# A change to a kernel

A Trainium2 kernel in raw Bass. Each change is traced through the code before it is run; then its result is given, and at the end why.

## The inputs

From the reference program:

~~~python
D_MODEL = 1024
BATCH = 1
SEQ = 1024
DEPTH = 1
DEC_BATCH = 8
DEC_SEQ = 16
PAST_LEN = 512
CHUNK = 64
N_META = 16
EPS = 1e-6
POOL_GROUPS = 4
POOL_WINDOWS = (2, 4, 8, 16)
POOL_GROUP_DIM = D_MODEL // POOL_GROUPS
POOL_WIDTH = POOL_GROUPS * POOL_GROUP_DIM
POOL_STATE = max(POOL_WINDOWS) - 1
N_HEADS = 8
N_KV_HEADS = 2
HEAD_DIM = D_MODEL // N_HEADS
KV_REP = N_HEADS // N_KV_HEADS
Q_WIDTH = N_HEADS * HEAD_DIM
KV_WIDTH = N_KV_HEADS * HEAD_DIM
N_IDX_HEADS = 4
IDX_DIM = 64
IDX_TOPK = 256
IDX_W_SCALE = (N_IDX_HEADS * IDX_DIM) ** -0.5
ATTN_SCALE = HEAD_DIM ** -0.5
QUERY_BLOCK = 128
ROPE_THETA = 500000.0
ROT_FRACTION = 4
IN_WIDTHS = (POOL_WIDTH, Q_WIDTH, KV_WIDTH, KV_WIDTH, N_IDX_HEADS * IDX_DIM, IDX_DIM, N_IDX_HEADS, D_MODEL, D_MODEL)
SPLIT_POINTS = tuple(int(s) for s in np.cumsum(IN_WIDTHS)[:-1])
IN_WIDTH = sum(IN_WIDTHS)
N_EXPERT_GROUPS = 4
EXPERTS_PER_GROUP = 8
N_EXPERTS = N_EXPERT_GROUPS * EXPERTS_PER_GROUP
EXPERT_TOPK = 2
def setup_inputs(seed: int = 0) -> dict:
    key = jax.random.key(seed)
    ks = jax.random.split(key, 22)
    def nrm(k, shape, scale=1.0):
        return jax.random.normal(k, shape, jnp.float32) * scale
    return {
        'x_prompt': nrm(ks[0], (BATCH, SEQ, D_MODEL)),
        'x_sample': nrm(ks[1], (DEC_BATCH, DEC_SEQ, D_MODEL)),
        'cache_k': nrm(ks[2], (DEPTH, DEC_BATCH, N_META + PAST_LEN, N_KV_HEADS, HEAD_DIM)),
        'cache_v': nrm(ks[3], (DEPTH, DEC_BATCH, N_META + PAST_LEN, N_KV_HEADS, HEAD_DIM)),
        'cache_idx_k': nrm(ks[4], (DEPTH, DEC_BATCH, N_META + PAST_LEN, IDX_DIM)),
        'state_pool': nrm(ks[5], (DEPTH, DEC_BATCH, POOL_STATE, POOL_WIDTH)),
        'meta_tokens': nrm(ks[6], (N_META, D_MODEL)),
        'norm_mix_g': 1.0 + nrm(ks[7], (DEPTH, D_MODEL), 0.01),
        'norm_ffn_g': 1.0 + nrm(ks[8], (DEPTH, D_MODEL), 0.01),
        'norm_final_g': 1.0 + nrm(ks[9], (D_MODEL,), 0.01),
        'w_in': nrm(ks[10], (DEPTH, D_MODEL, IN_WIDTH), D_MODEL ** -0.5),
        'w_pool': nrm(ks[11], (DEPTH, POOL_GROUPS, POOL_GROUP_DIM, POOL_GROUP_DIM), POOL_GROUP_DIM ** -0.5),
        'pool_scale': 1.0 + nrm(ks[12], (DEPTH, POOL_WIDTH), 0.01),
        'w_attn_out': nrm(ks[13], (DEPTH, Q_WIDTH, D_MODEL), Q_WIDTH ** -0.5),
        'w_out': nrm(ks[14], (DEPTH, D_MODEL, D_MODEL), D_MODEL ** -0.5),
        'w_router_group': nrm(ks[15], (DEPTH, D_MODEL, N_EXPERT_GROUPS), D_MODEL ** -0.5),
        'b_router_group': nrm(ks[16], (DEPTH, N_EXPERT_GROUPS), 0.01),
        'w_router_expert': nrm(ks[17], (DEPTH, D_MODEL, N_EXPERTS), D_MODEL ** -0.5),
        'b_router_expert': nrm(ks[18], (DEPTH, N_EXPERTS), 0.01),
        'w_expert_gate': nrm(ks[19], (DEPTH, N_EXPERTS, D_MODEL, D_EXPERT), D_MODEL ** -0.5),
        'w_expert_up': nrm(ks[20], (DEPTH, N_EXPERTS, D_MODEL, D_EXPERT), D_MODEL ** -0.5),
        'w_expert_down': nrm(ks[21], (DEPTH, N_EXPERTS, D_EXPERT, D_MODEL), D_EXPERT ** -0.5),
    }
def setup_inputs(seed=0):
    import zlib
    import numpy as np
    out = dict(_drawn_inputs(seed))
    spreads = {}
    factors = {}
    for name, (base, spread) in spreads.items():
        noise = np.random.default_rng([zlib.crc32(name.encode()), seed]).standard_normal(out[name].shape)
        drawn = base * np.exp(spread * noise) if base else spread * noise
        out[name] = jnp.asarray(drawn.astype(out[name].dtype))
    for name, factor in factors.items():
        out[name] = (out[name] * factor).astype(out[name].dtype)
    return out
~~~

## The kernel

This version passes the check below. Parts that the changes do not touch are left out, as marked.

~~~python
import math
from contextlib import ExitStack
import numpy as np
import concourse.bass as bass
from concourse import mybir
F32 = mybir.dt.float32
F32R = mybir.dt.float32r
BF16 = mybir.dt.bfloat16
I32 = mybir.dt.int32
U32 = mybir.dt.uint32
ALU = mybir.AluOpType
ACT = mybir.ActivationFunctionType
AX = mybir.AxisListType
P = 128
D = 1024
KD = D // P
# ... lines 17 to 22 left out
NT = NPT + 1
COLS = META + SEQ + DEC_B * DEC_S
TOK = COLS - META
# ... lines 26 to 35 left out
POOL_STATE = 15
C_Z, C_Q, C_KV, C_IDX, C_GA, C_GB = 0, 1024, 2048, 2560, 2884, 3908
# ... lines 38 to 43 stand in the diff
MASKED = -3.0e38
TAKEN = -3.4e38
# ... lines 46 to 56 left out
def build(nc, a):
    ctx = ExitStack()
    with ctx:
        def sb(name, shape, dt=F32):
            return ctx.enter_context(nc.sbuf_tensor(name, shape, dt))
        def sem(name):
            return ctx.enter_context(nc.semaphore(name))
        def sems(name, n):
            return [sem(f"{name}{i}") for i in range(n)]
# ... lines 66 to 125 left out
        with ExitStack() as index_stage:
            index_stage.enter_context(nc.sbuf_tensor("h_and_high_first", [P, 2 * KD * COLS + 2 * KD * 256], F32))
            idx_stage = index_stage.enter_context(nc.sbuf_tensor("index_stage", [P, 4, 1, IDXW], F32))
        with ExitStack() as slots_h:
            for q in range(1, 3):
                e_rest[q] = slots_h.enter_context(nc.sbuf_tensor(f"expert_rest{q}", [P, 2, KD, P], F32R))
                slots_h.enter_context(nc.sbuf_tensor(f"down_of_slot{q}", [P, D], F32))
            rowsT_lo = slots_h.enter_context(nc.sbuf_tensor("rowsT_lo", [P, 2, KD, P], F32R))
        RH = sb("region_h", [P, 9344])
        with ExitStack() as out_weights_lo:
            w_out_lo = out_weights_lo.enter_context(nc.sbuf_tensor("w_out_lo", [P, KD, D], F32R))
        e_high = [None] * 2
        with ExitStack() as expert_parts:
            expert_parts.enter_context(nc.sbuf_tensor("gathered_first", [P, 3072], F32))
# ... lines 140 to 145 stand in the diff
        with ExitStack() as merged:
            merged.enter_context(nc.sbuf_tensor("slot_first", [P, 4096], F32))
            m_hi = [merged.enter_context(nc.sbuf_tensor(f"merged_hi{q}", [P, KD, P], F32R)) for q in range(2)]
            m_lo = [merged.enter_context(nc.sbuf_tensor(f"merged_lo{q}", [P, KD, P], F32R)) for q in range(2)]
        with ExitStack() as slots_w:
            for q in (0, 3):
                e_rest[q] = slots_w.enter_context(nc.sbuf_tensor(f"expert_rest{q}", [P, 2, KD, P], F32R))
                slots_w.enter_context(nc.sbuf_tensor(f"down_of_slot{q}", [P, D], F32))
            e_high[0] = slots_w.enter_context(nc.sbuf_tensor("expert_high0", [P, 2, KD, P], F32R))
        with ExitStack() as first_group:
# ... lines 156 to 161 left out
        RW = sb("region_w", [P, 8192])
        def view(r, off, *dims):
            n = int(np.prod(dims))
            v = r[:, off:off + n]
            if len(dims) == 2:
                v = v.rearrange("p (a b) -> p a b", a=dims[0])
            if len(dims) == 3:
                v = v.rearrange("p (a b c) -> p a b c", a=dims[0], b=dims[1])
            return v
        sm_at = [0]
        def sm(*dims):
            off = sm_at[0]
            sm_at[0] += int(np.prod(dims))
            assert sm_at[0] <= 510
            return view(small, off, *dims)
# ... lines 177 to 180 left out
        iota4 = consts[:, K_I4:K_I4 + NG]
        siota = consts[:, K_SI:K_SI + 1]
        overthr = consts[:, K_THR:K_THR + OVER_J]
        repb = cbf[:, 0:8 * P].rearrange("p (b m) -> p b m", b=8)
        upper = cbf[:, 8 * P:9 * P]
# ... lines 186 to 192 stand in the diff
        mx1 = sm(8)
        nmx = sm(8)
        rsum = sm(8)
        rinv = sm(8)
        m8 = sm(2, 8)
        tnrm = sm(NT + 1, 2)
        fnrm = sm(NT, 2)
        mhalf = sm(1)
        vjunk = sm(1)
        eps_col = sm(1)
        froot = sm(NT + 1, 1)
        pjunk = sm(3)
# ... lines 205 to 258 left out
        PB = [view(RT, 1520, REP, 1040), view(RT, 5680, REP, 1040)]
        PB_FIRST = [RW[:, 4096 + 1040 * r:4096 + 1040 * (r + 1)] for r in range(3)] + [RW[:, 0:1040]]
        PT = view(RT, 9840, 3, 512)
# ... lines 262 to 267 left out
        wao_raw = [RK[:, 7168 - 3072 * q:7168 - 3072 * q + D].rearrange("p (k n) -> p k n", k=KD) for q in range(3)]
        mT = view(RH, 0, NT, KD, P)
        wout = view(RT, 0, KD, D)
        sB = view(RT, 8192, 2, TOK)
# ... lines 272 to 279 stand in the diff
        NSLOT = len(eslot)
        def e_gate(s):
# ... lines 282 to 286 left out
        hg = view(RT, 0, 3, D)
        hgT = view(RT, 3072, 2, KD, P)
        silu = view(RT, 5120, 2, P)
        actT = view(RT, 5376, 2, P)
        act_rows = view(RT, 10752, 2, P)
        ysb = view(RT, 5632, 3, D)
        y2 = [view(RW, 2048 * i, 2, D) for i in range(4)] + [view(RT, 8704, 2, D)] + [view(RQ, 2048 * i, 2, D) for i in range(4)]
# ... lines 294 to 304 left out
        r_lg = rtile(40)
# ... lines 306 to 320 left out
        r_rb = rtile(NE)
# ... lines 322 to 330 left out
        onehots = rtile(NT + 1, NE, dt=BF16)
        a_bf = rtile(NT, NE, dt=BF16)
# ... lines 333 to 338 left out
        bank = [ctx.enter_context(nc.psum_tensor(f"bank{i}", [P, 512], F32)) for i in range(8)]
        uA_d = nc.dram_tensor("gated_pool_scratch", (KD, P, TOK), F32, kind="Internal").ap()
        sB_d = nc.dram_tensor("gate_b_scratch", (KD, P, TOK), F32, kind="Internal").ap()
        h2_d = nc.dram_tensor("ffn_input_scratch", (TOK, D), F32, kind="Internal").ap()
# ... lines 343 to 461 left out
        x_in = sems("token_rows_in", NX)
        g1_in = sem("gmix_in")
        const_in = sem("const_in")
        late_in = sem("late_const_in")
# ... lines 466 to 468 left out
        stage_in = sems("w_stage_in", 4)
        idx_in = sems("index_weights_or_rows_in", 4)
# ... lines 471 to 481 left out
        wao_in = sems("w_attn_out_in", 3)
        wao_high = sem("late_w_high")
        wao_low = sem("late_w_rest")
        wp_in = sems("w_pool_in", 2)
# ... lines 486 to 491 left out
        nat_out = sems("nat_out", 6)
# ... lines 493 to 501 left out
        st_in = sems("pool_state_in", 2)
        win_done = sem("windows_done")
        pool_out = sems("pool_rows_out", 2)
        u_done = sem("gated_pool_done")
        u_out = sems("gated_pool_out", 2)
        sb_out = sems("gate_b_out", 2)
        kb_in = sems("cache_in", 3)
# ... lines 509 to 522 left out
        mu_in = sems("gated_pool_in", 2)
        sbi_in = sems("gate_b_in", 2)
# ... lines 525 to 529 left out
        m_high = sem("merged_high")
        m_low = sem("merged_rest")
        o7_done = sem("out_proj_done")
# ... lines 533 to 542 stand in the diff
        eexp_in = sem("expert_exp_wanted")
        eexp_done = sem("expert_exp_done")
# ... lines 545 to 556 left out
        ew_in = sems("expert_weights_in", NSLOT)
        hg_in = sems("rows_gathered", 3)
# ... lines 559 to 569 left out
        y_out = sems("y_out", 3)
# ... lines 571 to 588 left out
        def _(sp):
# ... lines 590 to 656 left out
            def load_x2(t):
                sp.dma_start(x2[:, t, :], a["xa"][META + P * t:META + P * (t + 1), :]).then_inc(tile_in[t], 16)
# ... lines 659 to 686 left out
            sp.dma_start(gffn, a["gffn"]).then_inc(g2_in, 16)
# ... lines 688 to 698 left out
            for t in range(NT - 1):
                if t in (3, 6):
# ... lines 701 to 708 stand in the diff
            sp.wait_ge(hg_in[0], 16)
            for e in range(5, NSLOT):
# ... lines 711 to 727 left out
            for t in range(NT):
                sp.wait_ge(fin_ready, t + 1)
                dst = a["o_y"][t * P:(t + 1) * P, :] if t < NPT else a["o_ys"]
                sp.dma_start(dst, x2[:, t, :]).then_inc(fin_out, 16)
# ... lines 732 to 738 left out
        def _(pe):
# ... lines 740 to 847 left out
            pe.wait_ge(ix_low, len(LOW_AT))
            pe.wait_ge(kic_in, 16)
# ... lines 850 to 856 stand in the diff
                pe.wait_ge(wp_in[g % 2], 16 * (g // 2 + 1))
                for cc in range(2):
# ... lines 859 to 878 left out
            def qk(x, r, m):
# ... lines 880 to 903 left out
                else:
# ... lines 905 to 908 left out
                    mm(b[:, 0:c1 - c0], repb[:, i, :], sbias[:, c0:c1], start=True, stop=False,
                       skip_group_check=True)
# ... lines 911 to 924 left out
            def p_values(x, j):
# ... lines 926 to 932 left out
                if j == nb - 1:
                    mm(out[:, :].rearrange("p (r t) -> p r t", r=REP)[:, :, CHUNK:P], values, PTC,
                       start=False, stop=True, skip_group_check=True).then_inc(a_o, 1)
# ... lines 936 to 949 left out
            def s_values(x):
# ... lines 951 to 955 left out
                for gg in range(KVH):
                    for j in range(5):
                        src = PT[:, t % 3, j * P:(j + 1) * P] if j < 4 else PT[:, (t + 1) % 3, 0:P]
                        last = mm(ob[:, 64 * gg:64 * gg + 64], v[:, j, gg * HD:(gg + 1) * HD],
                                  src[:, 64 * gg:64 * gg + 64], start=(j == 0), stop=(j == 4),
                                  skip_group_check=True)
# ... lines 962 to 1006 left out
            def out_half(t, hf, k0, k1):
                u = 2 * t + hf
                bk, cs = bank[4 + hf][:, :], slice(hf * 512, (hf + 1) * 512)
                hi, lo = m_hi[t % 2], m_lo[t % 2]
                if k0 == 0 and u >= 2:
                    pe.wait_ge(x2_ready, u - 1)
                for k in range(k0, k1):
                    mm(bk, hi[:, k, :], w_out_hi[:, k, cs], start=(k == 0), stop=False, skip_group_check=True)
                    mm(bk, hi[:, k, :], w_out_lo[:, k, cs], start=False, stop=False, skip_group_check=True)
                    last = mm(bk, lo[:, k, :], w_out_hi[:, k, cs], start=False, stop=(k == KD - 1), skip_group_check=True)
                if k1 == KD:
                    last.then_inc(o7_done, 1)
            def out_half_first(hf):
                bk, cs = bank[4 + hf][:, :], slice(hf * 512, (hf + 1) * 512)
                for k in range(KD):
                    pe.wait_ge(wao_high, KD * (1 + hf) + k + 1)
                    mm(bk, m_hi[0][:, k, :], w_out_hi[:, k, cs], start=(k == 0), stop=False, skip_group_check=True)
                pe.wait_ge(m_low, 1)
                for k in range(KD):
                    mm(bk, m_lo[0][:, k, :], w_out_hi[:, k, cs], start=False, stop=False, skip_group_check=True)
                for k in range(KD):
                    pe.wait_ge(wao_low, KD * (1 + hf) + k + 1)
                    last = mm(bk, m_hi[0][:, k, :], w_out_lo[:, k, cs], start=False, stop=(k == KD - 1), skip_group_check=True)
                last.then_inc(o7_done, 1)
            def x2_trans(t, hf):
# ... lines 1032 to 1054 stand in the diff
                for q in range(2):
                    last = mm(bank[2][:, 0:2 * NE], r_at_place[:, q, :], r_entry[:, t % 2, q, :], start=(t == 0 and q == 0),
                              stop=(t == NT - 1 and q == 1), skip_group_check=True)
# ... lines 1058 to 1063 left out
            for t in range(1, NT):
                pe.wait_ge(m_high, t + 1)
                pe.wait_ge(m_low, t + 1)
                if t >= 3:
# ... lines 1068 to 1081 stand in the diff
                out_half(t, 1, k1, KD)
            x2_trans(NT - 1, 1)
# ... lines 1084 to 1088 left out
            mm(bank[1][:, P:P + NE], onesb, onehots[:, NT, :], start=True, stop=True).then_inc(rank_done, 1)
# ... lines 1090 to 1113 left out
            def gate_up_split(e):
# ... lines 1115 to 1126 left out
                for k in range(KD):
                    last = mm(out, rowsT_lo[:, par, k, :], high[:, :, k, :], start=False, stop=(k == KD - 1),
                              skip_group_check=True)
# ... lines 1130 to 1166 left out
            for t in range(1, NT, 2):
                pe.wait_ge(tile_in[t], tile_seen[t] + 32)
                for hf in range(2):
# ... lines 1170 to 1172 left out
                    mm(b, ident, x2[:, t, cs], start=False, stop=True).then_inc(y1_pe, 1)
        @block.scalar
        def _(act):
            cp = nc.scalar.copy
            act.dma_start(consts[:, :], a["consts"][:, 0:K_END]).then_inc(const_in, 16)
            act.dma_start(gmix, a["gmix"]).then_inc(g1_in, 16)
            def square1(tt):
# ... lines 1180 to 1183 left out
                nc.scalar.activation(sqj[0:rows, :], xin[tt % NX][0:rows, :], ACT.Square, scale=1.0 / 32.0,
                                     accum_out=tnrm[0:rows, tt, 0:1]).then_inc(ms1_ready, 1)
# ... lines 1186 to 1191 left out
            def split_hi(n, m0=0, m1=None):
# ... lines 1193 to 1196 left out
                for m in range(m0, W_STEPS[n] if m1 is None else m1):
                    s = W_AT[n] + m
                    act.wait_ge(*staged(s))
                    cp(w_hi(n)[:, kk * m:kk * (m + 1), :], stage(s if s < KD else s % 4, kk, wd)).then_inc(w_hi_done, 1)
            def evac_nat(key):
# ... lines 1202 to 1205 left out
                if kind == "v":
                    cp(vS[:, tt, :], bk[:, 0:256]).then_inc(pj_evac, 1)
                    return
                nbuf_free(RI[key])
                cp(nbuf[0:rows, RI[key] % 6, :], bk[0:rows, 0:256]).then_inc(pj_evac, 1)
# ... lines 1211 to 1322 left out
            for n, (kind, b, _, _) in enumerate(PIECES):
# ... lines 1324 to 1326 left out
                for cc in range(2):
# ... lines 1328 to 1338 left out
                    for j, (c0, c1) in enumerate(COL3 if kind == "z" else TOK3):
                        u = U[kind, b, (cc, j)]
                        act.wait_ge(pj_done, u + 1)
                        if kind == "z":
                            cp(zT[:, cc, c0:c1], bank[u % 4][:, 0:c1 - c0]).then_inc(pj_evac, 1)
# ... lines 1344 to 1360 left out
            def tevac(x, j):
# ... lines 1362 to 1364 left out
                if kind == "p" and j == trs_of(x) - 1:
                    late = bank[3 + t % 2][0:CHUNK, :].rearrange("p (r t) -> p r t", r=REP)[:, :, CHUNK:P]
                    cp(PTC[0:CHUNK, :, :], late).then_inc(a_te, 1)
                elif kind == "p":
                    rows = key_tile(x, j)[1]
                    cp(PT[0:rows, t % 3, :], bank[3 + t % 2][0:rows, :]).then_inc(a_te, 1)
                elif j == 0:
                    cp(PT[:, t % 3, :], bank[3 + t % 2][:, :]).then_inc(a_te, 1)
                else:
                    cp(PT[0:32, t % 3, 0:P], bank[3 + t % 2][0:32, 0:P]).then_inc(a_te, 1)
            def wao_upper(c):
# ... lines 1376 to 1378 left out
                cp(wao_hi[c % 3][:, :, :], wao_raw[c % 3]).then_inc(wao_high, 1)
            def q_upper(x):
# ... lines 1381 to 1383 left out
                cp(qh[:, :, :], qT[:, hs, ts_]).then_inc(qk_high, 1)
            def first_group_steps(i):
                if i == 29:
# ... lines 1387 to 1390 left out
                    for m, (c0, c1) in enumerate(KEY_CHUNKS):
                        cp(k_hi_first[m][:, :], kT[:, 0, c0:c1]).then_inc(qk_high, 1)
                if i in (33, 34, 36, 37):
                    expo(PG[0], (33, 34, 36, 37).index(i))
                if i == 36:
                    act.wait_ge(pj_done, NU)
                    for c0, c1 in KEY_CHUNKS:
                        cp(k_hi[:, 1, c0:c1], kT[:, 1, c0:c1]).then_inc(qk_high, 1)
# ... lines 1399 to 1403 left out
            for st in STEPS[1:]:
# ... lines 1405 to 1408 left out
                for j in range(nb):
# ... lines 1410 to 1412 left out
                    if st == 0 and j == 3:
                        for m, (c0, c1) in enumerate(KEY_CHUNKS):
                            cp(k_hi[:, 0, c0:c1], k_hi_first[m][:, :]).then_inc(qk_high, 1)
# ... lines 1416 to 1426 left out
                    expo(S_STEP[st], 0)
            for c in range(1, KD):
# ... lines 1429 to 1443 stand in the diff
                act.wait_ge(eexp_in, t + 1)
                nc.scalar.activation(r_ex, r_dv, ACT.Exp).then_inc(eexp_done, 1)
            def merged_upper(t):
                if t >= 2:
                    act.wait_ge(o7_done, 2 * t - 2)
                cp(m_hi[t % 2][:, :, :], mT[:, t, :, :]).then_inc(m_high, 1)
            def wout_upper(hf):
                for k in range(KD):
                    cp(w_out_hi[:, k, hf * 512:(hf + 1) * 512], wout[:, k, hf * 512:(hf + 1) * 512]).then_inc(wao_high, 1)
# ... lines 1453 to 1462 left out
            for t in range(1, NT + 1):
# ... lines 1464 to 1477 left out
                else:
                    act.wait_ge(rstd_ready, NT)
                    act.wait_ge(h2_scaled, 1)
                    nc.scalar.activation(h2_last, h2_last, ACT.Copy, scale=tnrm[:, NT - 1, 1:2]).then_inc(h2_ready, 1)
                    act.wait_ge(h2_ready, NT)
                    act.dma_start(h2_d[(NT - 1) * P:NT * P, :], h2_last).then_inc(h2_last_out, 16)
# ... lines 1484 to 1486 left out
            def expert_upper(e):
# ... lines 1488 to 1490 left out
                cp(e_high[e % 2][:, 0, :, :], e_gate(e % NSLOT)).then_inc(wao_high, 1)
                cp(e_high[e % 2][:, 1, :, :], e_up(e % NSLOT)).then_inc(wao_high, 1)
            def rows_upper(e):
                for hf in range(2):
# ... lines 1495 to 1497 left out
                    cp(rowsT_hi[:, e % 2, 4 * hf:4 * hf + 4, :],
                       bank[4 + hf][:, :].rearrange("p (k t) -> p k t", k=4)).then_inc(te_evac, 1)
            def second_half(y):
                act.wait_ge(dn_done, y + 1)
                if y >= 3:
                    act.wait_ge(y_out[y % 3], 16 * (y // 3))
# ... lines 1504 to 1511 stand in the diff
            for e in range(NE):
                act.wait_ge(gu_done, e + 1)
# ... lines 1514 to 1523 left out
                cp(actT[:, e % 2, :], bank[6 + e % 2][:, 2 * P:3 * P]).then_inc(actT_ready, 1)
# ... lines 1525 to 1539 left out
            for t in range(NT):
# ... lines 1541 to 1546 left out
                else:
                    for hf in (1, 0):
                        act.wait_ge(y1_pe, t + 1 - hf)
                        nc.scalar.activation(fsq[:, t % 2, hf * 512:(hf + 1) * 512], bank[t - 1 + hf][:, :], ACT.Square,
                                             scale=1.0 / 32.0, accum_out=fnrm[:, t, hf:hf + 1]).then_inc(fms_ready, 1)
# ... lines 1552 to 1560 left out
        def _(dve):
            tt = nc.vector.tensor_tensor
            ts = nc.vector.tensor_scalar
            stt = nc.vector.scalar_tensor_tensor
            dve_n = [0]
            def link(ins):
                dve_n[0] += 1
                ins.then_inc(dve_c, 1)
                dve.wait_ge(dve_c, dve_n[0])
            def h_rows(tt):
# ... lines 1571 to 1573 left out
                stt(out=x, in0=x, scalar=tnrm[0:rows, tt, 1:2], in1=gmix[0:rows, :],
                    op0=ALU.mult, op1=ALU.mult).then_inc(hn_ready, 1)
            def h_rest(tt):
                c0, rows = tcols(tt)
                for hf in range(2):
                    dve.wait_ge(h_high, 2 * tt + hf + 1)
                    nc.vector.tensor_tensor(h_lo[:, 4 * hf:4 * hf + 4, c0:c0 + rows],
                        bank[6 + hf][:, :].rearrange("p (k t) -> p k t", k=4)[:, :, 0:rows],
                        h_hi[:, 4 * hf:4 * hf + 4, c0:c0 + rows].bitcast(F32), ALU.subtract).then_inc(h_ready, 1)
            def split_lo(n, m0, m1):
                wd = PIECES[n][3]
                kk = KD // W_STEPS[n]
                for m in range(m0, m1):
                    s = W_AT[n] + m
                    dve.wait_ge(w_hi_done, s + 1)
                    tt(w_lo(n)[:, kk * m:kk * (m + 1), :], stage(s if s < KD else s % 4, kk, wd),
                       w_hi(n)[:, kk * m:kk * (m + 1), :].bitcast(F32), ALU.subtract).then_inc(w_lo_done, 1)
            def index_rest(tt_):
                for key in IDX_KEYS[tt_]:
# ... lines 1593 to 1595 left out
                    if key[0] == "ki":
                        tt(ki_lo[:, c0:c0 + rows], bk[:, 0:rows], ki_hi[:, c0:c0 + rows].bitcast(F32),
                           ALU.subtract).then_inc(ix_low, 1)
# ... lines 1599 to 1629 left out
            for s, (i, (c0, c1), h) in enumerate(SCU):
# ... lines 1631 to 1633 left out
                if h == 0:
                    ts(dst, rel[:, s % NREL, 0:c1 - c0], w, None, ALU.mult).then_inc(sc_acc, 1)
                else:
                    dve.wait_ge(sc_acc, s)
                    stt(out=dst, in0=rel[:, s % NREL, 0:c1 - c0], scalar=w, in1=dst,
                        op0=ALU.mult, op1=ALU.add).then_inc(sc_acc, 1)
# ... lines 1640 to 1654 left out
            def bias_of(i):
                if i == 8:
                    ts(sbias[:, :], sc_s[:, 0:SK], BETWEEN, NEG_BIAS, ALU.is_gt, ALU.mult).then_inc(selected, 1)
# ... lines 1658 to 1671 left out
            def ttr(x, r):
# ... lines 1673 to 1677 left out
                for m, (c0, c1) in enumerate(ch):
                    n = S_AT[x] + r * len(ch) + m
                    dve.wait_ge(a_s, n + 1)
                    add = sc[i][:, c0:c1] if kind == "p" else zero[:, 0:c1 - c0]
                    nc.vector.tensor_tensor_reduce(out=probs_of(x, r)[:, c0:c1], in0=logits_bank(x, n)[:, 0:c1 - c0], in1=add,
                                                   scale=1.0, scalar=MASKED, op0=ALU.add, op1=ALU.max,
# ... lines 1684 to 1690 left out
                ts(stat(x, r, "neg"), src, -ATTN_SCALE, None, ALU.mult).then_inc(a_max, 1)
            def scale(x, r):
# ... lines 1693 to 1695 left out
                ts(p, p, stat(x, r, "inv"), None, ALU.mult).then_inc(a_p, 1)
            def oevac(x):
# ... lines 1698 to 1709 left out
                tt(lo, src, hi.bitcast(F32), ALU.subtract).then_inc(a_oe, 1)
# ... lines 1711 to 1713 left out
            def q_rest(x):
                qh, (hs, ts_), n = q_at(x)
                dve.wait_ge(qk_high, high_at(n))
                tt(o_hi[:, hs, ts_], qT[:, hs, ts_], qh[:, :, :].bitcast(F32), ALU.subtract).then_inc(qk_low, 1)
            q_rest(PG[0])
            for m, (c0, c1) in enumerate(KEY_CHUNKS):
                dve.wait_ge(qk_high, m + 2)
                tt(k_lo[:, 0, c0:c1], kT[:, 0, c0:c1], k_hi_first[m][:, :].bitcast(F32), ALU.subtract).then_inc(qk_low, 1)
# ... lines 1722 to 1749 left out
            for c in range(KD):
                dve.wait_ge(sbi_in[c % 2], 16 * (c // 2 + 1))
                dve.wait_ge(mu_in[c % 2], 16 * (c // 2 + 1))
                for j, (c0, c1) in enumerate(TOK3):
# ... lines 1754 to 1757 left out
                    tt(mtmp[:, u % 2, :], bank[u % 4][:, 0:384], sB[:, c % 2, c0:c1], ALU.mult).then_inc(b6_evac, 1)
                    dve.wait_ge(b6_evac, u + 1)
                    part = mT[:, c0 // P:c1 // P, c, :]
                    tt(part, part, mtmp[:, u % 2, :].rearrange("p (t x) -> p t x", x=P), ALU.add).then_inc(m_ready, 1)
            def resid(t, hf):
                dve.wait_ge(tile_in[t], tile_seen[t] + 16)
# ... lines 1764 to 1780 stand in the diff
                link(nc.vector.tensor_copy(r_gsel, r_i8g[:, 0:1]))
                link(ts(r_mk, iota4, r_gsel, None, ALU.is_equal))
                link(ts(r_mk2, r_mk, 1.0, 3.0e38, ALU.subtract, ALU.mult))
                link(tt(r_em, r_lg[:, 8:8 + NE].rearrange("p (a b) -> p a b", a=NG),
                        r_mk2.unsqueeze(2).to_broadcast([P, NG, EPG]), ALU.add))
                link(nc.vector.max(r_m8e, r_emf))
                link(nc.vector.max_index(r_i8e, r_m8e, r_emf))
                tt(r_dv, r_m8e[:, 1:2], r_m8e[:, 0:1], ALU.subtract).then_inc(eexp_in, 1)
# ... lines 1789 to 1791 left out
                link(tt(a_bf[:, t, :], r_oh[:, t, 0:NE], r_oh[:, t, NE:2 * NE], ALU.add))
                tt(onehots[:, t + 1, :], onehots[:, t, :], a_bf[:, t, :], ALU.add).then_inc(hot_ready, 1)
                dve.wait_ge(gexp_done, t + 1)
                dve.wait_ge(eexp_done, t + 1)
                link(ts(r_den, r_ex, 1.0, r_gs, ALU.add, ALU.mult))
                link(nc.vector.reciprocal(pairs[:, t, 0, 1:2], r_den))
                link(tt(pairs[:, t, 1, 1:2], pairs[:, t, 0, 1:2], r_ex, ALU.mult))
                if t >= 2:
                    dve.wait_ge(listed, t - 1)
                for q in range(2):
                    tt(r_entry[:, t % 2, q, :].rearrange("p (e w) -> p e w", w=2),
                       r_oh[:, t, q * NE:(q + 1) * NE].unsqueeze(2).to_broadcast([P, NE, 2]),
# ... lines 1804 to 1810 stand in the diff
                                                        accum_out=r_rank[:, t, q:q + 1]))
                if t >= 1:
# ... lines 1813 to 1817 left out
                link(stt(out=r_pos, in0=r_rank[:, t, :], scalar=float(NE), in1=r_if[:, t, :], op0=ALU.mult, op1=ALU.add))
# ... lines 1819 to 1822 left out
            def merged_rest(t):
# ... lines 1824 to 1826 left out
                tt(m_lo[t % 2][:, :, :], mT[:, t, :, :], m_hi[t % 2][:, :, :].bitcast(F32),
                   ALU.subtract).then_inc(m_low, 1)
            merged_rest(0)
            for hf in range(2):
                for k in range(KD):
# ... lines 1832 to 1853 stand in the diff
            found = bank[2][:, 0:2 * NE].rearrange("p (e w) -> p e w", w=2)
            link(ts(heads[:, :, 0], found[:, :, 0], float(SENT), None, ALU.add))
            ts(gidx, heads[:, :, 0], 1, None, ALU.logical_shift_right).then_inc(gidx_ready, 1)
            nc.vector.tensor_copy(pos_w[:, :, 1], found[:, :, 1])
# ... lines 1858 to 1865 stand in the diff
                link(nc.vector.tensor_tensor_scan(f_cum, f_one, f_flag.rearrange("p a b -> p (a b)"), 0.0, ALU.mult, ALU.add))
                link(ts(f_junk, f_cum, siota, 0.0, ALU.is_le, ALU.add, accum_out=f_id))
                link(nc.vector.tensor_copy(over_i[:, 0:1], f_id))
                nc.vector.tensor_copy(over_i[:, 1:2], f_cum[:, NE * OVER_J - 1:NE * OVER_J]).then_inc(over_ready, 1)
            def act_of(par):
                tt(actT[:, par, :], silu[:, par, :], bank[6 + par][:, P:2 * P], ALU.mult).then_inc(act_ready, 1)
            def expert_lower(e):
                for h, raw in ((0, e_gate(e % NSLOT)), (1, e_up(e % NSLOT))):
                    dve.wait_ge(wao_high, 3 * KD + 2 * e + h + 1)
                    tt(e_rest[e % NSLOT][:, h, :, :], raw, e_high[e % 2][:, h, :, :].bitcast(F32),
                       ALU.subtract).then_inc(wao_low, 1)
            def rows_lower(e):
                for hf in range(2):
                    dve.wait_ge(te_evac, 2 * e + hf + 1)
                    ks = slice(4 * hf, 4 * hf + 4)
                    tt(rowsT_lo[:, e % 2, ks, :], bank[4 + hf][:, :].rearrange("p (k t) -> p k t", k=4),
                       rowsT_hi[:, e % 2, ks, :].bitcast(F32), ALU.subtract).then_inc(rows_low, 1)
            def first_half(y):
# ... lines 1884 to 1886 left out
                ts(ysb[:, y % 3, 0:512], bank[2 * (y % 2)][:, :], pos_w[:, y, 1:2], None, ALU.mult).then_inc(y_ready, 1)
# ... lines 1888 to 1891 left out
            for e in range(NE):
# ... lines 1893 to 1895 left out
                tt(act_rows[:, e % 2, :], silu[:, e % 2, :], bank[6 + e % 2][:, P:2 * P], ALU.mult).then_inc(act_ready, 1)
# ... lines 1897 to 1907 left out
            with dve.If(n_over > 0):
                with dve.Fori(0, n_over) as it:
# ... lines 1910 to 1915 left out
                    ts(ysb[:, 0, 512:1024], bank[1][:, :], pos_w_o[:, 1:2], None, ALU.mult).then_inc(y_ready, 1)
            dve.wait_ge(gfin_in, 16)
            def combine(t):
                dve.wait_ge(tile_in[t], tile_seen[t] + 32)
                link(tt(x2[:, t, :], y2[t][:, 0, :], x2[:, t, :], ALU.add))
                tt(x2[:, t, :], y2[t][:, 1, :], x2[:, t, :], ALU.add).then_inc(y1_done, 1)
            def final(t):
                dve.wait_ge(frstd_ready, t + 1)
                link(nc.vector.reciprocal(froot[:, t, :], froot[:, t, :]))
                if t % 2 == 0:
                    stt(out=x2[:, t, :], in0=x2[:, t, :], scalar=froot[:, t, :], in1=gfin,
                        op0=ALU.mult, op1=ALU.mult).then_inc(fin_ready, 1)
# ... lines 1928 to 1942 left out
        def _(pool):
            tt = nc.gpsimd.tensor_tensor
            pool_n = [0]
            def link(ins):
                pool_n[0] += 1
                ins.then_inc(pool_c, 1)
                pool.wait_ge(pool_c, pool_n[0])
            link(nc.gpsimd.memset(mhalf, -0.5))
            link(nc.gpsimd.memset(eps_col, EPS))
            def split_lo(n):
                wd = PIECES[n][3]
                kk = KD // W_STEPS[n]
                for m in range(W_STEPS[n]):
                    s = W_AT[n] + m
                    pool.wait_ge(w_hi_done, s + 1)
                    tt(w_lo(n)[:, kk * m:kk * (m + 1), :], stage(s if s < KD else s % 4, kk, wd),
                       w_hi(n)[:, kk * m:kk * (m + 1), :].bitcast(F32), ALU.subtract).then_inc(w_lo_done, 1)
# ... lines 1960 to 1999 left out
            def rstd1(t):
                pool.wait_ge(ms1_ready, t + 1)
                rstd(tnrm, t, tcols(t)[1]).then_inc(rstd1_ready, 1)
# ... lines 2003 to 2005 left out
            for i in range(11):
                if i + 2 < 10:
                    rstd1(i + 2)
                if i == 2:
                    pool.dma_start(kiC[:, :, 0:CACHE], a["kiC"].rearrange("q p s -> p q s")).then_inc(kic_in, 16)
                    pool.dma_start(cbf_raw[:, :], a["cbf"]).then_inc(late_in, 16)
                    pool.dma_start(wrout, a["wrout"].rearrange("(k p) e -> p k e", p=P)).then_inc(late_in, 16)
                if i == 3:
# ... lines 2014 to 2026 stand in the diff
            pool.dma_start(list_d.rearrange("(p n) w -> p (n w)", p=P), empty_i).then_inc(list_init, 16)
            pool.wait_ge(list_init, 16)
# ... lines 2029 to 2038 left out
            def windows(g, cc):
# ... lines 2040 to 2059 left out
                tt(dst_s, cur_s[:, :, 15:31], z_s[:, :, 15:31], ALU.subtract).then_inc(win_done, 1)
# ... lines 2061 to 2065 left out
            def gate_mult(g):
                for cc in range(2):
# ... lines 2068 to 2070 left out
                    tt(u, u, sg[:, cc, :], ALU.mult).then_inc(u_done, 1)
# ... lines 2072 to 2107 left out
            for m, (c0, c1) in enumerate(KEY_CHUNKS):
                pool.wait_ge(qk_high, 3 + m + 2)
                tt(k_lo[:, 1, c0:c1], kT[:, 1, c0:c1], k_hi[:, 1, c0:c1].bitcast(F32), ALU.subtract).then_inc(k_low1, 1)
# ... lines 2111 to 2114 left out
            for c in range(KD):
                pool.wait_ge(wao_high, c + 1)
                tt(wao_lo[c % 3][:, :, :], wao_raw[c % 3], wao_hi[c % 3][:, :, :].bitcast(F32), ALU.subtract).then_inc(wao_low, 1)
# ... lines 2118 to 2123 left out
            for t in range(NT):
# ... lines 2125 to 2128 left out
                if t == NT - 1:
                    pool.wait_ge(x2_ready, 2 * NT)
                    tt(h2_last, x2[:, t, :], gffn, ALU.mult).then_inc(h2_scaled, 1)
                pool.wait_ge(ms_ready, t + 1)
                rstd(tnrm, t).then_inc(rstd_ready, 1)
            list_out(NT - 2)
            def gather(dst, idx, s):
                pool.indirect_dma_start(out=dst, out_offset=None, in_=h2_d,
                                        in_offset=bass.IndirectOffsetOnAxis(ap=idx, axis=0),
                                        bounds_check=TOK - 1, oob_is_err=False).then_inc(s, 16)
            def scatter(src, idx, s):
# ... lines 2140 to 2147 stand in the diff
                gather(hg[:, e, :], gidx[:, e:e + 1], hg_in[e])
            list_out(NT - 1)
# ... lines 2150 to 2161 left out
            with pool.If(n_over > 0):
                pool.wait_ge(dn_done, NE)
                with pool.Fori(0, n_over) as it:
# ... lines 2165 to 2173 left out
                    tt(pjunk[:, 0:1], mhalf, mhalf, ALU.add).then_inc(ov_c, 1)
                    gather(hg[:, 0, :], gidx_o[:, 0:1], ov_h)
                    pool.wait_ge(y_ready, NE + 1 + it)
                    tt(pjunk[:, 1:2], mhalf, mhalf, ALU.add).then_inc(ov_c, 1)
# ... lines 2178 to 2261 left out
~~~

## The check

Each version is built for the chip and then run in the instruction-level simulator with its race detector on. The run must end, and the outputs must be finite and agree with the reference within bounds. A version can fail by a data race, a semaphore race, a deadlock, NaN or inf, wrong values, a read of memory that it has not written, or a refusal by the build. The simulator fills memory that was never written with NaN and refuses most reads of bytes that still belong to an earlier tile.

## Change 1, to the kernel above

~~~diff
--- before.py
+++ after.py
@@ -38,6 +38,7 @@
 IDXW = IH * ID + ID + IH
 NE, DE = 32, 128
 NG, EPG = 4, 8
+RC = 8 + NE
 MAX_OVER = 2 * TOK // P
 OVER_J = TOK // P - 1
 SENT = 4096
@@ -140,6 +141,12 @@
             rowsT_hi = expert_parts.enter_context(nc.sbuf_tensor("rowsT_hi", [P, 2, KD, P], F32R))
             expert_parts.enter_context(nc.sbuf_tensor("act_and_rows_first", [P, 3584], F32))
             e_high[1] = expert_parts.enter_context(nc.sbuf_tensor("expert_high1", [P, 2, KD, P], F32R))
+        with ExitStack() as router_parts:
+            router_parts.enter_context(nc.sbuf_tensor("w_out_first", [P, 8192], F32))
+            x2T_lo = router_parts.enter_context(nc.sbuf_tensor("x2T_lo", [P, KD, P], F32R))
+            wr_parts = router_parts.enter_context(nc.sbuf_tensor("router_weight_parts", [P, KD, 2 * RC], F32R))
+            router_parts.enter_context(nc.sbuf_tensor("gap_of_parts", [P, 1024 - 16 * RC], F32))
+            x2T_hi = router_parts.enter_context(nc.sbuf_tensor("x2T_hi", [P, KD, P], F32R))
         RT = sb("region_t", [P, 11392])
         with ExitStack() as heads_lo_p:
             o_lo_p = heads_lo_p.enter_context(nc.sbuf_tensor("o_lo_prompt", [P, HEADS, SEQ], F32R))
@@ -186,7 +193,7 @@
         onesb = cbf[:, 9 * P:10 * P]
         pscale = sm(KD)
         wis = sm(10, IH)
-        rbias = sm(NG + NE)
+        rbias = sm(RC)
         wrout = sm(KD, NG + NE)
         gffnT = sm(KD)
         mx3 = sm(8, 3)
@@ -272,8 +279,7 @@
         mtmp = view(RT, 10496, 2, 384)
         x2 = view(RK, 0, NT, D)
         gffn = RK[:, 9216:10240]
-        h2 = view(RT, 8192, 2, D)
-        x2T = view(RT, 10240, KD, P)
+        h2 = RW[:, 3072:4096]
         rt = RS
         eslot = ([RW[:, 0:3072]] + [RH[:, 3072 * i:3072 * i + 3072] for i in range(2)] + [RW[:, 3072:6144]]
                  + [RQ[:, 3072 * i:3072 * i + 3072] for i in range(3)])
@@ -533,10 +539,12 @@
         x2_ready = sem("x2_ready")
         ms_ready = sem("mean_square_ready")
         h2_ready = sem("h2_ready")
-        h2_out = sems("h2_out", 2)
+        h2_out = sem("h2_out")
         h2_last_out = sem("last_h2_out")
         t7_done = sem("x2_transposed")
         t7_evac = sem("x2_transposed_evacuated")
+        t7_low = sem("x2_transposed_rest")
+        wr_split = sem("router_weights_split")
         lg_done = sem("router_logits_done")
         gexp_in = sem("group_exp_wanted")
         gexp_done = sem("group_exp_done")
@@ -701,8 +709,9 @@
                     sp.wait_ge(m_low, t)
                     load_e(t // 3)
                 sp.wait_ge(h2_ready, t + 1)
-                sp.dma_start(h2_d[t * P:(t + 1) * P, :], h2[:, t % 2, :]).then_inc(h2_out[t % 2], 16)
+                sp.dma_start(h2_d[t * P:(t + 1) * P, :], h2).then_inc(h2_out, 16)
             sp.wait_ge(o7_done, 2 * NT)
+            sp.wait_ge(h2_out, 16 * (NT - 1))
             load_e(3)
             sp.wait_ge(h2_last_out, 16)
             load_e(4)
@@ -850,7 +859,7 @@
             for tt in range(V_HEAD, 10):
                 proj_nat(("v", 0, tt))
                 scores(SC_PER_V * (tt - V_HEAD), SC_PER_V * (tt - V_HEAD + 1))
-            pe.wait_ge(late_in, 96)
+            pe.wait_ge(late_in, 112)
             nat_run([("k", 0, tt) for tt in TILES["k"]])
             def pool_prod(g):
                 pe.wait_ge(win_done, 2 * g + 2)
@@ -1032,23 +1041,32 @@
                 u = 2 * t + hf
                 pe.wait_ge(x2_ready, u + 1)
                 if u >= 2:
-                    pe.wait_ge(t7_evac, u - 1)
+                    pe.wait_ge(t7_low, u - 1)
                 for j in range(4):
                     k = 4 * hf + j
                     last = nc.tensor.transpose(bank[6 + hf][:, j * P:(j + 1) * P], x2[:, t, k * P:(k + 1) * P], ident)
                 last.then_inc(t7_done, 1)
             def logits(t):
-                pe.wait_ge(t7_evac, 2 * t + 2)
+                pe.wait_ge(t7_low, 2 * t + 1)
                 if t >= 2:
                     pe.wait_ge(pos_ready, t - 1)
+                if t == 0:
+                    pe.wait_ge(wr_split, 1)
                 for k in range(KD):
-                    last = mm(bank[t % 2][:, 0:NG + NE], x2T[:, k, :], wrout[:, k, :], start=(k == 0), stop=(k == KD - 1),
+                    if k == 4:
+                        pe.wait_ge(t7_evac, 2 * t + 2)
+                    mm(bank[t % 2][:, 0:2 * RC], x2T_hi[:, k, :], wr_parts[:, k, :], start=(k == 0), stop=False,
+                       skip_group_check=True)
+                for k in range(KD):
+                    if k == 4:
+                        pe.wait_ge(t7_low, 2 * t + 2)
+                    last = mm(bank[t % 2][:, 0:RC], x2T_lo[:, k, :], wr_parts[:, k, 0:RC], start=False, stop=(k == KD - 1),
                               skip_group_check=True)
                 last.then_inc(lg_done, 1)
             def rank(t):
                 pe.wait_ge(hot_ready, t + 1)
-                mm(bank[t % 2][:, 64:64 + NE], upper, a_bf[:, t, :], start=True, stop=False, skip_group_check=True)
-                mm(bank[t % 2][:, 64:64 + NE], onesb, onehots[:, t, :], start=False, stop=True,
+                mm(bank[t % 2][:, 96:96 + NE], upper, a_bf[:, t, :], start=True, stop=False, skip_group_check=True)
+                mm(bank[t % 2][:, 96:96 + NE], onesb, onehots[:, t, :], start=False, stop=True,
                    skip_group_check=True).then_inc(rank_done, 1)
             def listing(t):
                 pe.wait_ge(list_ready, t + 1)
@@ -1068,14 +1086,14 @@
                     listing(t - 3)
                 out_half(t, 0, 0, KD)
                 x2_trans(t - 1, 1)
-                k1 = 4 if t < NT - 1 else 1
+                k1 = 4 if t < NT - 1 else 2
                 out_half(t, 1, 0, k1)
                 if t >= 2:
                     rank(t - 2)
                 logits(t - 1)
                 if t == NT - 1:
-                    out_half(t, 1, k1, 6)
-                    k1 = 6
+                    out_half(t, 1, k1, 7)
+                    k1 = 7
                     rank(t - 1)
                     listing(t - 2)
                 x2_trans(t, 0)
@@ -1429,15 +1447,15 @@
                 wao_upper(c)
             def norm2(t):
                 act.wait_ge(x2_ready, 2 * t + 2)
-                if t >= 2:
-                    act.wait_ge(h2_out[t % 2], 16 * (t // 2))
-                nc.scalar.activation(h2[:, t % 2, :], x2[:, t, :], ACT.Square, scale=1.0 / 32.0,
+                if t >= 1:
+                    act.wait_ge(h2_out, 16 * t)
+                nc.scalar.activation(h2 if t < NT - 1 else RT[:, 0:D], x2[:, t, :], ACT.Square, scale=1.0 / 32.0,
                                      accum_out=tnrm[:, t, 0:1]).then_inc(ms_ready, 1)
             def x2t(t, hf):
                 act.wait_ge(t7_done, 2 * t + hf + 1)
                 if t >= 1:
                     act.wait_ge(lg_done, t)
-                cp(x2T[:, 4 * hf:4 * hf + 4, :], bank[6 + hf][:, :].rearrange("p (k t) -> p k t", k=4)).then_inc(t7_evac, 1)
+                cp(x2T_hi[:, 4 * hf:4 * hf + 4, :], bank[6 + hf][:, :].rearrange("p (k t) -> p k t", k=4)).then_inc(t7_evac, 1)
             def route_exp(t):
                 act.wait_ge(gexp_in, t + 1)
                 nc.scalar.activation(r_gexp, r_lg[:, 0:NG], ACT.Exp, bias=r_ngm, accum_out=r_gs).then_inc(gexp_done, 1)
@@ -1504,8 +1522,7 @@
                 nc.scalar.activation(ysb[:, y % 3, 512:1024], bank[2 * (y % 2) + 1][:, :], ACT.Copy,
                                      scale=pos_w[:, y, 1:2]).then_inc(y_act, 1)
             act.wait_ge(o7_done, 2 * NT)
-            for s in range(2):
-                act.wait_ge(h2_out[s], 16 * (NT // 2))
+            act.wait_ge(lg_done, NT)
             expert_upper(0)
             expert_upper(1)
             rows_upper(0)
@@ -1764,17 +1781,20 @@
                 dve.wait_ge(o7_done, 2 * t + hf + 1)
                 part = x2[:, t, hf * 512:(hf + 1) * 512]
                 tt(part, bank[4 + hf][:, :], part, ALU.add).then_inc(x2_ready, 1)
+            def x2t_rest(t, hf):
+                dve.wait_ge(t7_evac, 2 * t + hf + 1)
+                tt(x2T_lo[:, 4 * hf:4 * hf + 4, :], bank[6 + hf][:, :].rearrange("p (k t) -> p k t", k=4),
+                   x2T_hi[:, 4 * hf:4 * hf + 4, :].bitcast(F32), ALU.subtract).then_inc(t7_low, 1)
             def h2_of(t):
                 dve.wait_ge(rstd_ready, t + 1)
-                stt(out=h2[:, t % 2, :], in0=x2[:, t, :], scalar=tnrm[:, t, 1:2], in1=gffn,
+                stt(out=h2, in0=x2[:, t, :], scalar=tnrm[:, t, 1:2], in1=gffn,
                     op0=ALU.mult, op1=ALU.mult).then_inc(h2_ready, 1)
             def route(t):
                 lg, scale_x = bank[t % 2], tnrm[:, t, 1:2]
                 dve.wait_ge(lg_done, t + 1)
                 dve.wait_ge(rstd_ready, t + 1)
-                stt(out=r_lg[:, 0:NG], in0=lg[:, 0:NG], scalar=scale_x, in1=rbias[:, 0:NG], op0=ALU.mult, op1=ALU.add)
-                link(stt(out=r_lg[:, 8:8 + NE], in0=lg[:, NG:NG + NE], scalar=scale_x, in1=rbias[:, NG:NG + NE],
-                         op0=ALU.mult, op1=ALU.add))
+                link(stt(out=r_lg, in0=lg[:, 0:RC], scalar=scale_x, in1=rbias, op0=ALU.mult, op1=ALU.add))
+                link(stt(out=r_lg, in0=lg[:, RC:2 * RC], scalar=scale_x, in1=r_lg, op0=ALU.mult, op1=ALU.add))
                 link(nc.vector.max(r_m8g, r_lg[:, 0:8]))
                 ts(r_ngm, r_m8g[:, 0:1], -1.0, None, ALU.mult).then_inc(gexp_in, 1)
                 link(nc.vector.max_index(r_i8g, r_m8g, r_lg[:, 0:8]))
@@ -1804,7 +1824,7 @@
                        pairs[:, t, q, :].unsqueeze(1).to_broadcast([P, NE, 2]), ALU.mult)
             def place(t):
                 dve.wait_ge(rank_done, t + 1)
-                link(nc.vector.tensor_copy(r_rb, bank[t % 2][:, 64:64 + NE]))
+                link(nc.vector.tensor_copy(r_rb, bank[t % 2][:, 96:96 + NE]))
                 for q in range(2):
                     link(nc.vector.tensor_tensor_reduce(out=r_junk[:, q, :], in0=r_oh[:, t, q * NE:(q + 1) * NE],
                                                         in1=r_rb, scale=1.0, scalar=0.0, op0=ALU.mult, op1=ALU.add,
@@ -1832,22 +1852,37 @@
                     part = slice(hf * 512, (hf + 1) * 512)
                     dve.wait_ge(wao_high, KD * (1 + hf) + k + 1)
                     tt(w_out_lo[:, k, part], wout[:, k, part], w_out_hi[:, k, part].bitcast(F32), ALU.subtract).then_inc(wao_low, 1)
-            link(nc.vector.memset(r_lg[:, 4:8], MASKED))
+            dve.wait_ge(late_in, 112)
+            nc.vector.memset(rbias[:, NG:8], MASKED)
+            for o in (0, RC):
+                nc.vector.memset(wr_parts[:, :, o + NG:o + 8].bitcast(F32), 0.0)
+            link(nc.vector.tensor_copy(wr_parts[:, :, 0:NG], wrout[:, :, 0:NG]))
+            link(nc.vector.tensor_copy(wr_parts[:, :, 8:RC], wrout[:, :, NG:NG + NE]))
+            tt(wr_parts[:, :, RC:RC + NG], wrout[:, :, 0:NG], wr_parts[:, :, 0:NG].bitcast(F32), ALU.subtract)
+            tt(wr_parts[:, :, RC + 8:2 * RC], wrout[:, :, NG:NG + NE], wr_parts[:, :, 8:RC].bitcast(F32),
+               ALU.subtract).then_inc(wr_split, 1)
             link(nc.vector.memset(onehots[:, 0, :], 0.0))
             merged_rest(1)
             for t in range(NT):
                 resid(t, 0)
+                if t >= 1:
+                    x2t_rest(t - 1, 1)
                 if t >= 2:
                     place(t - 2)
                 if t >= 1:
                     route(t - 1)
                 if t == NT - 1:
                     place(t - 1)
+                if 1 <= t < NT - 1:
+                    x2t_rest(t, 0)
                 resid(t, 1)
+                if t == 0 or t == NT - 1:
+                    x2t_rest(t, 0)
                 if t < NT - 1:
                     if t + 2 < NT:
                         merged_rest(t + 2)
                     h2_of(t)
+            x2t_rest(NT - 1, 1)
             route(NT - 1)
             place(NT - 1)
             dve.wait_ge(listed, NT)
@@ -1858,8 +1893,6 @@
             def overflow_table():
                 dve.wait_ge(rank_done, NT + 1)
                 link(nc.vector.memset(f_one, 1.0))
-                overflow_counts()
-            def overflow_counts():
                 link(nc.vector.tensor_copy(r_rb, bank[1][:, P:P + NE]))
                 link(tt(f_flag, r_rb.unsqueeze(1).to_broadcast([P, OVER_J, NE]),
                         overthr.unsqueeze(2).to_broadcast([P, OVER_J, NE]), ALU.is_gt))
@@ -2014,13 +2047,14 @@
                     pool.dma_start(pscale, a["pscale"]).then_inc(late_in, 16)
                     pool.dma_start(gffnT, a["gffnT"]).then_inc(late_in, 16)
                     pool.dma_start(entry[:, :], a["entry"]).then_inc(late_in, 16)
-                    pool.dma_start(rbias, a["rbias"]).then_inc(late_in, 16)
+                    pool.dma_start(rbias[:, 0:NG], a["rbias"][:, 0:NG]).then_inc(late_in, 16)
+                    pool.dma_start(rbias[:, 8:RC], a["rbias"][:, NG:NG + NE]).then_inc(late_in, 16)
                 if i >= 1:
                     for key in IDX_KEYS[i - 1]:
                         rope(key)
             nat_run([("k", 0, tt) for tt in TILES["k"]])
             pool.wait_ge(rope_done, N_K)
-            pool.wait_ge(late_in, 96)
+            pool.wait_ge(late_in, 112)
             link(tt(wrout, wrout, gffnT.unsqueeze(2).to_broadcast([P, KD, NG + NE]), ALU.mult))
             pool.wait_ge(sc_acc, len(SCU))
             link(nc.gpsimd.memset(empty_i, SENT))
@@ -2140,8 +2174,7 @@
                 pool.indirect_dma_start(out=y_d, out_offset=bass.IndirectOffsetOnAxis(ap=idx, axis=0), in_=src,
                                         in_offset=None, bounds_check=2 * TOK - 1, oob_is_err=False).then_inc(s, 16)
             pool.wait_ge(o7_done, 2 * NT)
-            for s in range(2):
-                pool.wait_ge(h2_out[s], 16 * (NT // 2))
+            pool.wait_ge(h2_out, 16 * (NT - 1))
             pool.wait_ge(h2_last_out, 16)
             pool.wait_ge(gidx_ready, 1)
             for e in range(3):
~~~

### Trace

1. Hunks in order.
 - `RC = 8 + NE` = 40.
 - `router_parts`, laid under RT: 8192 words, `x2T_lo` (1024), `wr_parts` (8×80 = 640), a gap, `x2T_hi` (1024).
 - `rbias` goes from 36 to 40 words.
 - `h2` becomes the single buffer `RW[:, 3072:4096]`; the old `x2T` goes.
 - `h2_out` becomes one semaphore; `t7_low` and `wr_split` are new.
 - SP adds a wait before `load_e(3)`.
 - PE: `late_in` 112; transposes wait on `t7_low`; logits are split into three terms over 80 columns; rank moves to columns 96:128; the last tile is cut at 2 and 7.
 - ACT: `norm2`, `x2t` and the waits ahead of `expert_upper`.
 - DVE: `x2t_rest`, a two-step `route`, the weight split, new loop order.
 - Pool: two rbias DMAs, 112, and the `h2_out` wait.

2. Space in `small`. The printed `sm` calls sum to 8+40+40+288+8+24+8+8+8+8+16+20+18+1+1+1+10+3 = 510, with NT = 9. The assert is `<= 510`, so the printed calls just fit. Lines 205 to 258 are left out, so another `sm` cannot be excluded, but none is printed.

3. RT overlay. `x2T_lo` is 8192:9216, `wr_parts` 9216:9856, the gap 384 words to 10240, `x2T_hi` 10240:11264, inside 11392. Earlier tenants are `sB` (8192:10496), `mtmp` (10496:11264) and `PT` (from 9840). DVE itself read `sB` and `mtmp` before it writes `wr_parts`, and its waits on `b6_evac` cover the `sB` reads. ACT's first `x2T_hi` write follows `t7_done`, which follows `x2_ready` from DVE, so `mtmp` is dead by then.

4. A later tenant: `e_high[1]` sits at 3072+2048+3584 = 8704 to 10752, over all three new tensors. ACT writes it in `expert_upper(1)`. Is logits(8) finished? `act.wait_ge(lg_done, NT)` was added in front, and the last logits matmul follows `t7_low` 18, so the DVE reads of `x2T_hi` are finished as well. The removed `h2_out` waits protected the old h2 at these bytes, which no longer lives there.

5. h2 in RW. Stacked under RW, `merged` has `slot_first` at 0:4096, `m_hi` at 4096:6144 and `m_lo` above. Slot 0 is `RW[:, 0:3072]`. So 3072:4096 is free until slot 3 (3072:6144) is loaded. `load_e(3)` now waits `o7_done` 18 and `h2_out` 16·8 = 128, all eight DMAs. That closes the overlap.

6. One h2 buffer, one semaphore. Tile 0: ACT writes junk, DVE overwrites after `rstd_ready` 1, SP sends, +16. Tile 1: `norm2(1)` waits 16 before touching h2. Tile 5 waits 80. Could a later DMA supply increments to an earlier wait? DMA t is issued after `h2_ready` t+1, itself after `norm2(t)` saw 16t, so just one is in flight. Tile 8 writes `RT[:, 0:D]` after `x2_ready` 18, hence after every out-projection matmul. The gather into `hg[:, 0]` is behind `h2_last_out`, which descends from `ms_ready` 9. Ordered.

7. `late_in`: `cbf_raw`, `wrout`, `pscale`, `gffnT`, `entry` and two rbias pieces make 7×16 = 112, matching the printed waits on PE, DVE and Pool. DVE's memset of `rbias[:, 4:8]` misses both DMA ranges (0:4 and 8:40).

8. DVE reads `wrout` for the split while waiting only on `late_in`. Has Pool's in-place multiply by `gffnT` finished? It is linked on `pool_c`, and Pool later gives `wao_low`, `win_done` and `u_done`. The gated-pool rows that DVE waits for through `mu_in` descend from `u_done`. The multiply is therefore earlier.

9. Are all of `wr_parts` written? Columns 4:8 and 44:48 by memset, 0:4 and 8:40 by copies, 40:44 and 48:80 by subtraction: all 80. The copies are linked before the subtractions read them. `wr_split` rides the last DVE write; the unlinked one in front precedes it in a strict FIFO engine. PE waits `wr_split` at t = 0. The zero memset goes through a float32 view of an F32R tensor; the Trainium skill does not say whether a builder objects.

10. Arithmetic. Columns 0:40 collect hi·hi plus lo·hi, columns 40:80 hi·lo. `route` adds both, scaled, to rbias. Columns 4:8 give 0 + MASKED, as the old memset gave, finite. `r_lg` is 40 wide. Each `stt` has one PSUM input.

11. PSUM. Logits occupy 0:80, rank 96:128, the total 128:160. `start=True` clears the bank's bits, per the Trainium skill's PSUM page, so could it break an open group? Logits(t) is one uninterrupted group within its bank, and rank's two matmuls likewise. Logits(t) waits `pos_ready` t-1, so DVE has left bank t%2. Banks 6 and 7: ACT reads, then DVE after `t7_evac`, then PE after `t7_low` u-1; the three never meet.

12. Reuse of `x2T_hi` and `x2T_lo`. `x2t(t, hf)` waits `lg_done` t, and logits(t-1) needed `t7_low` 2t, so DVE's reads are over. DVE's lo write follows `t7_evac`, hence the same `lg_done`.

13. Deadlock, first trips. DVE t=0: resid(0,0), resid(0,1), rest(0,0). t=1: resid(1,0), rest(0,1), route(0), rest(1,0), resid(1,1). PE t=1: out_half(1,0), x2_trans(0,1), four k steps, logits(0) needing `t7_low` 2, x2_trans(1,0) needing `x2_ready` 3 and `t7_low` 1, then the rest. Everything is given earlier.

14. Middle, t=5: rest(5,0) stands ahead of resid(5,1), so ACT must run `x2t(5,0)` before `norm2(5)`. Those ACT lines (1464 to 1477) are left out; no cycle is printed. DVE's place(3) needs rank(3), ahead of logits(4) on PE; logits(4) needs `pos_ready` 3, given by place(2) one trip earlier.

15. Last, t=8: rest(7,1), place(6), route(7), place(7), resid(8,1), rest(8,0). PE: steps 0:2, rank(6), logits(7), 2:7, rank(7), listing(6), x2_trans(8,0) with `t7_low` 15, step 7:8 giving `o7_done` 18. Rank(7) needs route(7), which needs `listed` 6, given by listing(5) at the head of this trip. x2_trans(8,1) needs `t7_low` 16, already given. No cycle.

16. Weighing: no printed line yields a fault. The riskiest new access is `e_high[1]` written over the router tensors, closed by `act.wait_ge(lg_done, NT)`. The remaining doubt is the unseen ACT order and the F32R memset. Forecast: it should pass.

Verdict before the run: it passes the check (chance of passing: 77 in 100).

### Result

The version passed the check. It also gave the right result on a Trainium2 chip.

## Why change 1 passed

A near version failed with a data race:

~~~text
RaceCondition: Single-core race (core 0)
WRITE(region_w) without proper synchronization with prior op WRITE(region_w) that updates expert_weights_in3 to 16, but this WRITE only waited on expert_weights_in3 >= 0. The prior op is SDMA packets on HWDGE queue of SP (qSPDynamicHW) engines 0,1,2,3,4,5,6,7,8,9,10,11,12,13,14,15 (#205 on engine 0).
Prior Instruction I-402 :  SP DMACopy wait:S[h2_out]>=128 out=[dt.float32@region_w_set+3072:[[8192, 128], [1, 1024]]] in=[dt.float32@in_wg_set+393216:[[1024, 128], [1, 1024]]] queue=qSPDynamicHW mode=Copy oob_is_err=True cce_op=AluOpType.bypass single_packet=False ant_dge_precooked=True  update:S[expert_weights_in3]+=16
[cut]
~~~

From that version to this one:

~~~diff
--- before.py
+++ after.py
@@ -1450,5 +1450,5 @@
                 if t >= 1:
                     act.wait_ge(h2_out, 16 * t)
-                nc.scalar.activation(h2, x2[:, t, :], ACT.Square, scale=1.0 / 32.0,
+                nc.scalar.activation(h2 if t < NT - 1 else RT[:, 0:D], x2[:, t, :], ACT.Square, scale=1.0 / 32.0,
                                      accum_out=tnrm[:, t, 0:1]).then_inc(ms_ready, 1)
             def x2t(t, hf):
~~~

The change gives `h2` one buffer, `RW[:, 3072:4096]`, inside expert slot 3 (`RW[:, 3072:6144]`). SP refills that slot in `load_e(3)` after `o7_done` 18 and `sp.wait_ge(h2_out, 16 * (NT - 1))`, which is 128. Those waits order the load after the eight DMAs of tiles 0 to 7. They say nothing of the ninth `norm2`, which needs `x2_ready` 18, and DVE can give that only after `o7_done` 18. So the tile-8 Square and the load may run together.

In the near version that Square still wrote `h2`. The message names as prior write I-402, SP's copy after `h2_out` >= 128 into region_w at 3072, 1024 words. The second write is cut off; the only line that differs moves the tile-8 Square alone, and with it moved the race is gone, so it is that Square.

Here `h2 if t < NT - 1 else RT[:, 0:D]` sends the scratch elsewhere. Those bytes held `wout` and then, written over it, `w_out_lo`, whose readers are done before the last matmuls that give `o7_done` 18. Their next use, `hg[:, 0]`, waits for `h2_last_out`, which ACT raises only after that Square, through `rstd_ready` NT.

The rule comes from the code and the message: a wait on a buffer's DMAs does not cover a scratch write that no DMA follows.

The trace in hindsight. Step 6 decides it: tile 8 writes `RT[:, 0:D]`, and the gather there is ordered. Step 5's "That closes the overlap" holds only because of that; the near version had the same wait on the eight DMAs and raced. Step 16 named `e_high[1]` as the riskiest access and passed over this one.

Step 15 is loose in "Rank(7) needs route(7), which needs `listed` 6": rank(7) waits `hot_ready` 8, which route(7) raises before its own `listed` wait; it is place(6), ahead of route(7), that waits `listed` 6 first, and place(7) has route(7)'s wait in front.

Step 3's list of earlier tenants omits `PB[1]`, 5680:9840. Steps 8 and 14 rest partly on left-out lines. The pass settles, for the simulator, the open doubts on the F32R memset, the `small` total and the unseen ACT order; the chip run gave the right result.

To carry over. When a buffer is moved into memory that a later load refills, list every writer, the last trip's scratch output included, and check that the load's wait covers each one, not just the DMAs that drain the buffer.
